# A change to a kernel

A Trainium2 kernel in raw Bass. Each change is traced through the code before it is run; then its result is given, and at the end why.

## The inputs

From the reference program:

~~~python
D_MODEL = 2048
BATCH = 1
SEQ = 256
DEPTH = 1
GRID_W = 64
N_MIXERS = 3
NORM_EPS = 1e-6
NEG_INF = -1e30
DA_HEADS = 8
DA_HEAD_DIM = 128
DA_WIDTH = DA_HEADS * 2 * DA_HEAD_DIM
DA_Q_BLOCK = 128
GLA_HEADS = 4
GLA_KEY_DIM = D_MODEL // 2
GLA_VAL_DIM = D_MODEL
GLA_DK = GLA_KEY_DIM // GLA_HEADS
GLA_DV = GLA_VAL_DIM // GLA_HEADS
GLA_GATE_RANK = 16
GLA_TAU = 16.0
GLA_CHUNK = 64
NA_HEADS = 64
NA_HEAD_DIM = 32
NA_WIDTH = NA_HEADS * NA_HEAD_DIM
NA_ROWS = 8
NA_COLS = 16
MOE_GROUPS = 4
MOE_EXPERTS_PER_GROUP = 8
MOE_EXPERTS = MOE_GROUPS * MOE_EXPERTS_PER_GROUP
MOE_TOP_K = 2
MOE_D_FF = 512
MOE_BLOCK = 128
kernel_name = "hybrid_diffattn_gla_natten_hmoe_encoder"
~~~

The reference program's inputs, by name, type and shape:

~~~text
x: float32 [1, 256, 2048]
c: float32 [1, 2048]
ada_w: float32 [1, 2048, 12288]
ada_b: float32 [1, 12288]
norm1_g: float32 [1, 2048]
norm2_g: float32 [1, 2048]
router_g_w: float32 [1, 2048, 4]
router_g_b: float32 [1, 4]
router_e_w: float32 [1, 2048, 32]
router_e_b: float32 [1, 32]
moe_w_gu: float32 [1, 32, 2048, 1024]
moe_w_d: float32 [1, 32, 512, 2048]
da_w_in: float32 [1, 2048, 6144]
da_w_out: float32 [1, 2048, 2048]
da_lam_q1: float32 [1, 128]
da_lam_k1: float32 [1, 128]
da_lam_q2: float32 [1, 128]
da_lam_k2: float32 [1, 128]
da_subln_g: float32 [1, 256]
gla_w_in: float32 [0, 2048, 6176]
gla_gate_w2_f: float32 [0, 16, 1024]
gla_gate_b_f: float32 [0, 1024]
gla_gate_w2_b: float32 [0, 16, 1024]
gla_gate_b_b: float32 [0, 1024]
gla_norm_g: float32 [0, 512]
gla_w_out: float32 [0, 2048, 2048]
na_w_in: float32 [0, 2048, 6144]
na_rpb: float32 [0, 64, 15, 31]
na_w_out: float32 [0, 2048, 2048]
final_g: float32 [2048]
~~~

## The kernel

This version passes the check below. Parts that the changes do not touch are left out, as marked.

~~~python
import math
from contextlib import ExitStack
import concourse.bass as bass
from concourse import mybir
P = 128
T = 256
TT = T // P
D = 2048
KT = D // P
HEADS, HD = 8, 128
VD = 2 * HD
EXPERTS, GROUPS, PER_GROUP = 32, 4, 8
# ... lines 13 to 19 left out
RUN = 4
EPS = 1e-6
LAM_INIT = 0.8 - 0.6 * math.exp(-0.3 * 0)
# ... lines 23 to 29 left out
ADA_CH = 4
# ... lines 31 to 33 left out
        self.engine, self.sem, self.base, self.n = engine, sem, 0, 0
    def link(self, ins):
        self.n += 1
        ins.then_inc(self.sem, 1)
        self.engine.wait_ge(self.sem, self.base + self.n)
    def start_loop(self, turn, per_turn):
        self.before, self.per_turn = self.base + self.n, per_turn
# ... lines 41 to 44 left out
def encoder_layer(nc, x, c, ada_w, ada_b, norm1_g, norm2_g, router_g_w, router_g_b, router_e_w, router_e_b,
# ... lines 46 to 51 left out
    with ctx:
        def sb(name, shape, dt=f32):
            return ctx.enter_context(nc.sbuf_tensor(name, shape, dt))
        def sem(name):
            return ctx.enter_context(nc.semaphore(name))
# ... lines 57 to 62 left out
        ident = sb("ident", [P, P])
        ones = sb("ones", [P, P])
        before = sb("before", [P, P])
        vcols = sb("vcols", [P, 54])
        adab = sb("adab", [P, 32])
        quads = sb("quads", [P, 80])
# ... lines 69 to 76 left out
        x_tok = region_a[:].rearrange("p (a d) -> p a d", a=TT)
# ... lines 78 to 102 left out
        neg_dist = carve(4608, TT, T)
# ... lines 104 to 110 left out
        raw_vecs, raw_adab = o_norm[:, 0, 0:P], o_norm[:, 1, 0:P]
        raw_quads = carve(3072, RUN * P)
# ... lines 113 to 140 left out
        psum = ctx.enter_context(nc.psum_tensor("psum", [P, 8, 512], f32))
        B_Q, B_K, B_V, B_S, B_AT, B_O, B_MOD = 0, 1, 2, 3, 5, 6, 7
# ... lines 143 to 155 left out
        BLOCK_BANKS = (dict(u=B_AT, s4b22=B_O, a12b21=B_S, s1t1=B_S + 1, a22t4=B_MOD),
                       dict(u=B_S, s4b22=B_S + 1, a12b21=B_O, s1t1=B_AT, a22t4=B_MOD))
        GATE1_BANK = (B_V, B_S, B_S + 1, B_MOD)
        B_G, B_GU, B_HT, B_D = 0, 4, 5, 6
        C_G, N1_G, F_G, SUB_G, LAM = 0, 16, 32, 48, 50
# ... lines 161 to 166 left out
        neg_lam = stat[:, 16:17]
        lam_tmp = stat[:, 17:21]
# ... lines 169 to 174 left out
        w_used = sem("w_used")
        first_loaded = [sem(f"first_loaded{i}") for i in range(3)]
        early_loaded = [sem(f"early_loaded{i}") for i in range(6)]
        pair_loaded = [sem(f"pair_loaded{i}") for i in range(6)]
        early_done, part_done, part_kept, parts_added, rest_done, rest_ready = map(
            sem, ("early_done", "part_done", "part_kept", "parts_added", "rest_done", "rest_ready"))
# ... lines 181 to 188 stand in the diff
        vecs_transposed, cols_ready = sem("vecs_transposed"), sem("cols_ready")
        silu_exp = sem("silu_exp")
        lam_prod, lam_summed, lam_exp = sem("lam_prod"), sem("lam_summed"), sem("lam_exp")
        x_squared, x_root, x_scaled, eps_ready = map(sem, ("x_squared", "x_root", "x_scaled", "eps_ready"))
# ... lines 193 to 197 left out
        s_done, s_read, max_ready, e_done, a_ready = map(sem, ("s_done", "s_read", "max_ready", "e_done", "a_ready"))
        at_done, at_copied, o_done, o_squared, o_mean, o_root, o_rstd, o_normed, ot_done, ot_copied = map(
            sem, ("at_done", "at_copied", "o_done", "o_squared", "o_mean", "o_root", "o_rstd", "o_normed",
                  "ot_done", "ot_copied"))
        last_d, last_o, part_squared, part_gained, scaled = map(
# ... lines 203 to 206 left out
        blocks_ready, t_ready, block_done, block_kept, block_read = map(
# ... lines 208 to 210 left out
        x1_transposed, x1_copied, logits_added, router_scaled, bias_parted, bias_spread, y_started = map(
# ... lines 212 to 269 left out
        spare_halves = ((o_items, ada_ring[:, 1, :]), (gate2, ada_ring[:, 3, :]), (region_a[:, 0:D], region_a[:, D:]),
                        (held[:, 0:D], held[:, D:]))
        HALF_SPARE, half_home = (1, 3), ada_ring[:, 0, :]
        def load_spare(queue, i, halves=(0, 1)):
            m, j = SPARE[i]
            for half in halves:
                dst = spare_halves[i][half]
                queue.dma_start(dst.rearrange("p (j x) -> p j x", j=1), w_gu(m)[:, j:j + 1, D * half:D * (half + 1)])\
# ... lines 278 to 281 left out
        def feature_quad(row, k):
            return row[:, 512 * (k // RUN):512 * (k // RUN + 1)].rearrange("p (q kk) -> p kk q", kk=RUN)[:, k % RUN, :]
        def by_feature(row):
            return row.rearrange("p (q kk) -> p kk q", kk=RUN)
        def by_tile(row):
            return row.rearrange("p (kk q) -> p kk q", kk=RUN)
# ... lines 288 to 290 left out
            return slice(4 * FIRST_WIDE + 8 * n, 4 * FIRST_WIDE + 8 * n + 8)
        def out_chunk(row, ch):
            return by_tile(row[:, 512 * (ch // 2):512 * (ch // 2 + 1)])[:, :, 64 * (ch % 2):64 * (ch % 2) + 64]
# ... lines 294 to 307 stand in the diff
                    rows = w_ada[:, 4 * j:4 * j + 4, :]
                    if b < 2:
                        half = ADA_BLK // 2
                        for i in range(2):
                            at = D * i + half * b
                            sp.dma_start(dst[:, :, half * i:half * (i + 1)], rows[:, :, at:at + half])\
                                .then_inc(ada_loaded[j], 16)
                    else:
                        at = (0 if b % 2 else D) + ADA_BLK * (b // 2)
                        sp.dma_start(dst, rows[:, :, at:at + ADA_BLK]).then_inc(ada_loaded[j], 16)
            def load_early(q):
                for j in range(3):
                    sp.dma_start(half_slot(j, q % 2), w_in[:, 4 * q:4 * q + 4, early_cols(j)])\
                        .then_inc(early_loaded[3 * (q % 2) + j], 16)
# ... lines 322 to 329 stand in the diff
                        .then_inc(pair_loaded[3 * (q % 2) + j], 16)
            load_ada(0)
# ... lines 332 to 340 stand in the diff
            load_ada(5)
            sp.wait_ge(w_used, 1)
            load_early(2)
            load_pair(2)
            load_ada(6)
            load_ada(7)
            sp.wait_ge(w_used, 3)
# ... lines 348 to 354 left out
            by_quad = router_w[:].rearrange("p (j kk) n -> p kk j n", kk=RUN)
            for kk in range(RUN):
                sp.dma_start(by_quad[:, kk, :, 0:GROUPS],
                             router_g_w[0].rearrange("(j p kk) n -> p kk j n", p=P, kk=RUN)[:, kk, :, :])\
                    .then_inc(router_loaded, 16)
                sp.dma_start(by_quad[:, kk, :, GROUPS:],
                             router_e_w[0].rearrange("(j p kk) n -> p kk j n", p=P, kk=RUN)[:, kk, :, :])\
                    .then_inc(router_loaded, 16)
            sp.dma_start(router_b[:, 0:GROUPS], router_g_b[0:1, :].to_broadcast([P, GROUPS])).then_inc(router_loaded, 16)
            sp.dma_start(router_b[:, GROUPS:],
                         router_e_b[0:1, :].to_broadcast([P, EXPERTS])).then_inc(router_loaded, 16)
            for ch in range(OUT_CH):
                n = QKV_CH + ch
                sp.wait_ge(w_used, n - RING + 1)
                sp.dma_start(slot16(n % RING), w_out[:, :, VD * ch:VD * (ch + 1)]).then_inc(w_loaded[n % RING], 16)
                if ch == 5:
                    sp.wait_ge(o_done, HEADS)
                    sp.wait_ge(ada_used, 24 * ADA_CH)
# ... lines 373 to 377 left out
            def load_item(m, e, parts=range(RING), first=0):
                gu, dn = w_gu(e), w_d(e)
                for turn, j in enumerate(parts, first):
                    if isinstance(m, int) and (m, j) in SPARE:
                        continue
                    sp.wait_ge(w_used, slot_free(m, turn))
                    s = moe_slot(m, turn)
                    if isinstance(m, int) and (m, j) == HALF_SPARE:
                        sp.dma_start(ring[:, s, D:].rearrange("p (j x) -> p j x", j=1),
                                     gu[:, j:j + 1, D:]).then_inc(w_loaded[s], 16)
# ... lines 388 to 394 left out
            sp.wait_ge(w_used, QKV_CH + PAIR)
# ... lines 396 to 398 left out
            sp.wait_ge(w_used, MOE_CH0)
            load_spare(sp, 2)
            sp.wait_ge(logits_added, OUT_CH)
            sp.dma_start(half_home.rearrange("p (j x) -> p j x", j=1),
                         w_gu(HALF_SPARE[0])[:, HALF_SPARE[1]:HALF_SPARE[1] + 1, 0:D]).then_inc(half_loaded, 16)
# ... lines 404 to 423 left out
            for q in range(4):
                sp.wait_ge(w_used, slot_free(m, SECOND_DOWN + q // 2))
# ... lines 426 to 434 left out
            store(0, SCALED, D)
            sp.wait_ge(out_ready, 3)
            sp.wait_ge(scaled, 2)
            store(1, 0, D)
            sp.wait_ge(stored, 48)
        @block.gpsimd
        def _(gp):
            step = Chain(gp, consts_step)
            nc.gpsimd.memset(ones[:], 1.0).then_inc(consts_ready, 1)
            step.link(nc.gpsimd.memset(ident[:], 0.0))
            nc.gpsimd.affine_select(out=ident[:], in_=ident[:], compare_op=ALU.not_equal, fill=1.0, base=0,
                                    pattern=[[-1, P]], channel_multiplier=1).then_inc(consts_ready, 1)
            step.link(nc.gpsimd.memset(before[:], 0.0))
            nc.gpsimd.affine_select(out=before[:], in_=before[:], compare_op=ALU.is_ge, fill=1.0, base=0,
                                    pattern=[[-1, P]], channel_multiplier=1).then_inc(consts_ready, 1)
            nc.gpsimd.iota(slot_no[:], pattern=[[1, SLOTS]], base=1, channel_multiplier=0,
# ... lines 451 to 456 stand in the diff
                    gp.dma_start(ada_ring[:, j % ADA_CH, :].rearrange("p (k n) -> p k n", k=2),
                                 w_ada[:, 2 * j:2 * j + 2, bass.ds(n * 2 * ADA_BLK, 2 * ADA_BLK)])\
                        .then_inc(wide_loaded[j % ADA_CH], 16)
            gp.wait_ge(mod_summed, FIRST_WIDE + WIDE - 1)
            gp.dma_start(x_nat, x[0].rearrange("(a p) d -> p a d", p=P)).then_inc(x_again, 16)
            gp.wait_ge(ada_used, 24 * ADA_CH)
            gp.wait_ge(mod_ready, 12)
            nc.gpsimd.tensor_tensor(diag, ident[:].unsqueeze(1).to_broadcast([P, KT, P]),
                                    mod[:, G1:G1 + KT].unsqueeze(2).to_broadcast([P, KT, P]), ALU.mult)\
                .then_inc(diag_ready, 1)
            gp.wait_ge(w_used, MOE_CH0 + RING + 1)
            gp.wait_ge(mod_ready, 24)
            nc.gpsimd.tensor_tensor(diag, ident[:].unsqueeze(1).to_broadcast([P, KT, P]),
                                    mod[:, G2:G2 + KT].unsqueeze(2).to_broadcast([P, KT, P]), ALU.mult)\
                .then_inc(diag_ready, 1)
            gp.wait_ge(gate_spread, 8)
            nc.gpsimd.tensor_tensor(diag, ident[:].unsqueeze(1).to_broadcast([P, KT, P]),
                                    vcols[:, F_G:F_G + KT].unsqueeze(2).to_broadcast([P, KT, P]), ALU.mult)\
                .then_inc(diag_ready, 1)
            gp.wait_ge(tables_ready, 1)
            extra_groups = gp.value_load(extra_i[0:1, EXTRA:EXTRA + 1], min_val=0, max_val=EXTRA // QUAD)
            for q in range(3):
                cols = slice(512 * q, 512 * (q + 1))
                gp.wait_ge(y_added, extra_groups * 8 + (8 * (MAIN - 1) + TT * q + TT))
                nc.gpsimd.tensor_tensor(x_res[:, :, cols], y_acc[:, :, cols],
                                        final_gain[:, cols].unsqueeze(1).to_broadcast([P, TT, 512]), ALU.mult)\
                    .then_inc(part_gained, 1)
# ... lines 484 to 500 stand in the diff
                              start=True, stop=True)
                return last
# ... lines 503 to 509 stand in the diff
            def sum_rows(n):
                pe.wait_ge(ada_used, FIRST_WIDE * ADA_CH + 8 * n + 8)
                pe.wait_ge(mod_ready, FIRST_WIDE + 2 * n)
                for q in range(4):
                    j, kk = q // 2, 2 * (q % 2)
                    last = mm(psum[32 * q:32 * q + 32, B_MOD, 0:2 * P].rearrange("p (kk f) -> p kk f", kk=2), ones[:, 0:32],
                              wide_acc[n % 2][:, 512 * j:512 * (j + 1)].rearrange("p (f kk) -> p kk f", kk=RUN)[:, kk:kk + 2, :],
                              start=True, stop=True)
                last.then_inc(mod_summed, 1)
            def turn_rows(n):
                pe.wait_ge(rows_kept, n + 1)
                for i in range(2):
                    last = nc.tensor.transpose(psum[:, B_MOD, 2 * P + P * i:2 * P + P * (i + 1)],
                                               rows_of(n)[:, P * i:P * (i + 1)], ident[:])
                last.then_inc(mod_turned, 1)
            def sum_both(b):
                pe.wait_ge(ada_used, (b + 2) * ADA_CH)
# ... lines 527 to 538 stand in the diff
                    for a in range(TT):
                        at = (k % 2) * T + a * P
                        last = mm(psum[:, r % 4, at:at + P], x_tok[:, a, P * k:P * (k + 1)], rstd_diag[:, a, :],
                                  start=True, stop=True)
                last.then_inc(x_transposed, 1)
            for _ in range(WARM_H):
                mm(psum[:, B_GU, 0:T], ident[:], x_tok[:, 0, 0:T], start=True, stop=True)
            sum_mod(0, 0)
            def scores(h, par):
# ... lines 548 to 555 left out
                for a in range(TT):
                    if h:
                        pe.wait_ge(s_read, h * 2 + (a - 1))
                    for i in range(2):
                        last = mm(psum[:, B_S + a, T * i:T * (i + 1)], q_t[:, par, i, P * a:P * (a + 1)],
# ... lines 561 to 598 left out
            def qk_product(h, par, j, between=None):
# ... lines 600 to 608 left out
                last.then_inc(w_used, 1)
            def v_product(h, par):
# ... lines 611 to 617 left out
                last.then_inc(w_used, 1)
# ... lines 619 to 638 left out
            def early_part(n, s):
                i, j = EARLY[n]
                k0, k1 = STEPS[s]
                q = k0 // 4
                if s == 0:
                    pe.wait_ge(first_loaded[j], 16)
                else:
                    pe.wait_ge(early_loaded[3 * (q % 2) + j], 16 * (q // 2 + 1))
                for a in range(2):
                    for k in range(k0, k1):
                        if n == 0 and a == 0:
                            pe.wait_ge(h_ready, k + 1)
                        last = product(EARLY_BANK[n], j, half_slot(j, q % 2), k % 4, k, i, a,
                                       start=k == 0 and a == 0, stop=k == KT - 1, skip_group_check=True)
                return last
            def pair_part(q, u):
# ... lines 655 to 658 left out
                for a in range(2):
                    for kk in range(4):
                        last = product(B_S, j, half_slot(3 + j, q % 2), kk, 4 * q + kk, i, a, start=kk == 0, stop=kk == 3)
                last.then_inc(part_done, 1)
            def rest_product(h, j, between=None):
# ... lines 664 to 673 left out
                                       stop=k == KT - 1)
                last.then_inc(rest_done if h == 2 else w_used, 1)
            for n in (0, 1, 4, 5, 2, 3):
                if n == 1:
# ... lines 678 to 687 stand in the diff
                last = early_part(n, 2)
                if n == 5:
                    last.then_inc(w_used, 2)
                    sum_both(4)
                pair_part(1, n)
            for n in range(6):
                last = early_part(n, 3)
                if n == 5:
                    last.then_inc(w_used, 3)
                    sum_both(6)
                pair_part(2, n)
            for n in range(4):
                early_part(n, 4).then_inc(early_done, 1)
            scores(0, 0)
            early_part(4, 4).then_inc(early_done, 1)
            early_part(5, 4).then_inc(w_used, 3)
# ... lines 704 to 734 left out
            def out_part(ch, k0, k1):
# ... lines 736 to 741 left out
                if k1 == KT:
                    last.then_inc(w_used, 1)
# ... lines 744 to 809 left out
            def two_chunks(p):
# ... lines 811 to 820 left out
                if p == 0:
                    pe.wait_ge(gate_ready, 4)
                    pe.wait_ge(bias_parted, 1)
                    mm(psum[:, B_MOD, 0:36], ones[:], bias_part, start=True, stop=True).then_inc(bias_spread, 1)
# ... lines 825 to 848 left out
                block_product(bank["a22t4"], a22, c1, 8).then_inc(w_used, 2)
            two_chunks(0)
            two_chunks(1)
            for i, (a, ch) in enumerate(PAIR_ORDER):
# ... lines 853 to 859 left out
                last.then_inc(w_used if a else pair_done, 1)
# ... lines 861 to 877 left out
            mm(psum[:, B_HT, 32:64], ones[:], chosen[:, 0, :], start=False, stop=True).then_inc(ranked, 1)
            mm(psum[:, B_D + 1, 0:32], ones[:], chosen[:, 0, :], start=True, stop=False)
            mm(psum[:, B_D + 1, 0:32], ones[:], chosen[:, 1, :], start=False, stop=True).then_inc(counted, 1)
            def moe_group(g, first=False, tail=False):
# ... lines 882 to 891 left out
                def last_two():
                    m = g * QUAD + 2
                    for i, turn in ((2, 0), (3, SECOND_GU)):
                        for j in range(4):
# ... lines 896 to 906 left out
                            last.then_inc(w_used, 1)
                        pe.wait_ge(hid_ready, g * QUAD + (i + 1))
                        pe.wait_ge(ht_copied, g * QUAD + i)
                        nc.tensor.transpose(psum[:, B_HT, 0:P], hid_s[3], ident[:]).then_inc(ht_done, 1)
                    pe.wait_ge(o_ready, g * 4 * QUAD + 4)
                    for j in range(2):
# ... lines 913 to 920 left out
                        last.then_inc(w_used, 1)
# ... lines 922 to 952 left out
                for i in range(2 if tail else QUAD):
                    m = g * QUAD + i
                    for j in range(4):
# ... lines 956 to 970 left out
                        for kk in range(4):
                            k = 4 * j + kk
                            row = half_home if halved and kk < 2 else ring[:, s, :]
# ... lines 974 to 979 left out
                        if j < 3:
                            last.then_inc(w_used, 1)
                    last.then_inc(w_used, 1)
# ... lines 983 to 993 left out
                    nc.tensor.transpose(psum[:, B_HT, 0:P], hid_s[3], ident[:]).then_inc(ht_done, 1)
# ... lines 995 to 997 left out
                    for j in (4, 5):
# ... lines 999 to 1006 left out
                        last.then_inc(w_used, 1)
# ... lines 1008 to 1018 left out
                for a in range(TT):
                    for n in range(4):
# ... lines 1021 to 1026 left out
                        mm(psum[:, B_G + n, :], sel_t[:, a, :], o_items[:, 512 * n:512 * (n + 1)],
# ... lines 1028 to 1036 left out
            pe.end_ifs()
            with pe.Fori(1, MAIN - 1) as g:
                moe_group(extra_groups + g)
            moe_group(extra_groups + (MAIN - 1), tail=True)
# ... lines 1041 to 1059 stand in the diff
            act.wait_ge(x_squared, TT)
            A(rstd, ssq, ACT.Sqrt, scale=1.0 / D, bias=eps_col).then_inc(x_root, 1)
            def copy_x(r):
                act.wait_ge(x_transposed, r + 1)
                A(region_b[:, 512 * r:512 * (r + 1)], psum[:, r % 4, :], ACT.Copy).then_inc(x_copied, 1)
            for r in range(8):
                copy_x(r)
            def exps(h):
                for a in range(TT):
                    act.wait_ge(max_ready, h * 2 + (a + 1))
                    for i in range(2):
                        A(prob[:, a, i, :], prob[:, a, i, :], ACT.Exp, bias=neg_max[:, a, i:i + 1],
                          accum_out=den[:, a, i:i + 1]).then_inc(e_done, 1)
            def copy_qkv(h, par, j):
                dst = (q_t, k_t, v_tok)[j][:, par, :, :].rearrange("p a b -> p (a b)")
                n = EARLY.index((h, j)) if h < 2 else None
                if n is None:
                    act.wait_ge(w_used, h * 3 + (j + 1))
                elif n < 5:
                    act.wait_ge(early_done, n + 1)
                else:
                    act.wait_ge(w_used, 9)
                A(dst, psum[:, B_Q + j if n is None else EARLY_BANK[n], :], ACT.Copy,
                  scale=HD ** -0.5 if j == 0 else 1.0).then_inc(qkv_ready, 1)
            def copy_probs(h):
                act.wait_ge(at_done, h + 1)
                A(prob_t.rearrange("p a b c -> p (a b c)"), psum[:, B_AT, :], ACT.Copy).then_inc(at_copied, 1)
            def norm_out(h):
# ... lines 1088 to 1092 left out
                A(omid, omid, ACT.Sqrt).then_inc(o_root, 1)
# ... lines 1094 to 1097 left out
            def copy_out(h):
                act.wait_ge(ot_done, h + 1)
                for half in range(2):
                    A(attn_t[:, bass.ds(h * 2 + half, 1), :].rearrange("p a b -> p (a b)"),
                      psum[:, B_AT, T * half:T * (half + 1)], ACT.Copy,
                      scale=vcols[:, SUB_G + half:SUB_G + half + 1]).then_inc(ot_copied, 1)
# ... lines 1104 to 1119 left out
            def modulate(s):
                act.wait_ge(a1_ready, s + 1)
                act.wait_ge(mod_ready, SHIFTED[s])
                for k in range(*STEPS[s]):
                    A(h_t[:, k, :], h_t[:, k, :], ACT.Identity, scale=a1[:, k:k + 1],
                      bias=mod[:, SH1 + k:SH1 + k + 1]).then_inc(h_ready, 1)
            def keep_part(q, u):
                j, i = u // 2, u % 2
                act.wait_ge(part_done, 6 * q + u + 1)
                if q == 2:
                    act.wait_ge(parts_added, 3)
                A((part_more if q else part_sum)(i, j), psum[:, B_S, :], ACT.Copy, scale=HD ** -0.5 if j == 0 else 1.0)\
                    .then_inc(part_kept, 1)
# ... lines 1133 to 1138 stand in the diff
                        modulate(q + 2)
                    keep_part(q, u)
                if q == 0:
                    modulate(2)
# ... lines 1143 to 1149 stand in the diff
                copy_qkv(h, h, j)
            copy_probs(0)
            exps(1)
            norm_out(0)
# ... lines 1154 to 1166 left out
            def keep_gate1(n, b):
                act.wait_ge(gate_spread, n + 1)
                A(by_feature(gate1[:, 512 * n:512 * (n + 1)]), by_tile(psum[:, b, :]), ACT.Copy).then_inc(gate_ready, 1)
# ... lines 1170 to 1173 left out
            act.wait_ge(x_again, 16)
            act.wait_ge(w_used, QKV_CH)
            for j in range(4):
                for a in range(TT):
                    cols = slice(512 * j, 512 * (j + 1))
                    A(by_tile(x_res[:, a, cols]), by_feature(x_nat[:, a, cols]), ACT.Copy).then_inc(x_turned, 1)
# ... lines 1180 to 1199 left out
            def keep_block(dst, bank, scale=1.0):
                A(dst, psum[:, bank, 0:VD], ACT.Copy, scale=scale).then_inc(block_kept, 1)
            for p in range(2):
# ... lines 1203 to 1213 left out
                act.wait_ge(w_used, QKV_CH + c2 + 1)
# ... lines 1215 to 1222 left out
            A(rstd, rstd, ACT.Sqrt).then_inc(x1_root, 1)
            act.wait_ge(shifted, 1)
            A(rt_exp_in, rt_exp_in, ACT.Exp).then_inc(route_exp, 1)
            act.wait_ge(shifted, 2)
            A(rt_gap, rt_gap, ACT.Exp).then_inc(route_exp, 1)
            def keep_spread(vec, first_spread, by_quads):
                for n in range(4):
# ... lines 1230 to 1233 left out
                    A(dst, src, ACT.Copy).then_inc(gate_ready, 1)
            def moe_group(g, first=False, tail=False):
                for i in range(QUAD):
                    m = g * QUAD + i
                    if tail and i == 3:
                        act.wait_ge(w_used, (g * QUAD + 2) * RING + (MOE_CH0 + SECOND_GU + 4))
                    else:
                        act.wait_ge(w_used, m * RING + (MOE_CH0 + 4))
                    A(hid_s[0], psum[:, B_GU, 0:P], ACT.Exp, scale=-1.0).then_inc(gate_exp, 1)
                    if i == 0:
                        act.wait_ge(selt_done, g + 1)
                        A(sel_t.rearrange("p a b -> p (a b)"), psum[:, B_HT, 0:T], ACT.Copy).then_inc(selt_copied, 1)
                    act.wait_ge(ht_done, m + 1)
                    dst = hid_t2 if tail and i == 3 else hid_t
                    A(dst.rearrange("p a b -> p (a b)"), psum[:, B_HT, 0:P], ACT.Copy).then_inc(ht_copied, 1)
                    if first and i == 1:
                        act.wait_ge(w_used, MOE_CH0 + RING + 2)
                        A(region_a[:].rearrange("p (j q kk) -> p j kk q", j=TT * 4, kk=RUN),
                          region_b[:].rearrange("p (j kk q) -> p j kk q", j=TT * 4, kk=RUN), ACT.Copy).then_inc(y_started, 1)
# ... lines 1253 to 1268 left out
            A(stat[:, 44:45], stat[:, 43:44], ACT.Sqrt).then_inc(act_step, 1)
            for q in range(4):
                for a in range(TT):
# ... lines 1272 to 1274 left out
                    A(sq_junk, y_acc[:, a, 512 * q:512 * (q + 1)], ACT.Square,
                      accum_out=ssq8[:, a, q:q + 1]).then_inc(part_squared, 1)
            act.wait_ge(x2_mean, 1)
            A(rstd, rstd, ACT.Sqrt).then_inc(x2_root, 1)
            act.wait_ge(fin_step, 1)
            act.wait_ge(part_gained, 3)
            A(x_res[:, 0, SCALED:1536], x_res[:, 0, SCALED:1536], ACT.Copy, scale=rstd[:, 0:1]).then_inc(scaled, 1)
            A(x_res[:, 1, 0:1536], x_res[:, 1, 0:1536], ACT.Copy, scale=rstd[:, 1:2]).then_inc(scaled, 1)
        @block.vector
        def _(dve):
            v = nc.vector
# ... lines 1286 to 1311 stand in the diff
                    dve.wait_ge(mod_summed, b - 3)
                acc_b = acc_of(b)
                for kk in range(4):
                    k = 4 * j + kk
# ... lines 1316 to 1324 left out
                dve.wait_ge(ada_used, b * ADA_CH + (j + 1))
            def wide_chunk(at):
                n, j = at // 8 - FIRST_WIDE // 2, at % 8
                dve.wait_ge(wide_loaded[j % ADA_CH], 16 * (2 * n + j // ADA_CH + 1))
                if j == 0 and n:
                    dve.wait_ge(mod_summed, 6 if n == 1 else FIRST_WIDE + n - 1)
                row = wide_acc[n % 2]
                for i in range(2):
                    k = 2 * j + i
                    w = ada_ring[:, j % ADA_CH, 1024 * i:1024 * (i + 1)]
# ... lines 1335 to 1343 left out
            def keep_mod(n):
# ... lines 1345 to 1347 left out
                v.tensor_tensor(by_row(mod[:, tile_columns(n)]),
                                psum[:, B_MOD, 2 * P:].rearrange("p (i q r) -> p i q r", i=2, q=4)[:, :, :, 0],
                                by_row(quads[:, 8 * n:8 * n + 8]), ALU.add).then_inc(mod_ready, 2)
            def keep_first(b):
                def by_vec(t, at):
                    return t[:, 0:2 * KT].rearrange("p (s k) -> p s k", s=2)[:, :, at]
                src = psum[:, B_MOD, 4 * (b % 2):4 * (b % 2) + 4]
                dve.wait_ge(mod_summed, b + 1)
                if b < 2:
                    at = slice(2 * b, 2 * b + 2)
                    v.tensor_tensor(by_vec(mod, at), src.rearrange("p (s k) -> p s k", s=2), by_vec(adab, at), ALU.add)\
                        .then_inc(mod_ready, 1)
                else:
                    at = slice(4 * (b // 2), 4 * (b // 2) + 4)
                    vec = SH1 if b % 2 else SC1
                    v.tensor_tensor(mod[:, vec + at.start:vec + at.stop], src, adab[:, vec + at.start:vec + at.stop],
# ... lines 1364 to 1367 left out
                v.scalar_tensor_tensor(out=a1[:, at], in0=mod[:, SC1 + at.start:SC1 + at.stop], scalar=1.0,
                                       in1=vcols[:, N1_G + at.start:N1_G + at.stop],
                                       op0=ALU.add, op1=ALU.mult).then_inc(a1_ready, 1)
            def add_parts():
                for n in range(3):
                    at = slice(1024 * n, 1024 * (n + 1))
# ... lines 1374 to 1379 stand in the diff
            for a in range(TT):
                v.tensor_scalar(rstd_diag[:, a, :], ident[:], rstd[:, a:a + 1], None, ALU.mult).then_inc(x_scaled, 1)
            for j in range(1, ADA_CH):
                ada_chunk(0, 0, j)
            keep_first(0)
            for b in range(1, 8):
                for j in range(ADA_CH):
# ... lines 1387 to 1392 stand in the diff
                if b == 5:
                    dve.wait_ge(part_kept, 12)
                    add_parts()
            def add_bias(h):
                step.link(v.tensor_scalar(neg_dist, neg_dist, 0.5, None, ALU.mult))
                for a in range(TT):
# ... lines 1399 to 1401 left out
                    v.tensor_tensor(prob[:, a, :, :], psum[:, B_S + a, :].rearrange("p (i k) -> p i k", i=2),
                                    neg_dist[:, a:a + 1, :].to_broadcast([P, 2, T]), ALU.add).then_inc(s_read, 1)
                    dve.wait_ge(s_read, h * 2 + (a + 1))
                    v.reduce_max(neg_max[:, a, :], prob[:, a, :, :], X, negate=True).then_inc(max_ready, 1)
            def combine(h):
                for a in range(TT):
                    dve.wait_ge(e_done, h * 4 + (2 * a + 2))
                    step.link(v.reciprocal(rden[:, a, :], den[:, a, :]))
                    step.link(v.tensor_tensor(rden[:, a, 1:2], rden[:, a, 1:2], neg_lam, ALU.mult))
# ... lines 1411 to 1418 left out
            def chunks(first, n):
                for at in range(first, first + n):
                    wide_chunk(at)
            def keep_rest(h, j):
                if h == 2:
                    dve.wait_ge(rest_done, j + 1)
                else:
                    dve.wait_ge(w_used, 10 + j)
# ... lines 1427 to 1485 left out
            v.tensor_tensor(s4, a12, s2, ALU.subtract).then_inc(blocks_ready, 1)
# ... lines 1487 to 1490 left out
            dve.wait_ge(router_loaded, 160)
# ... lines 1492 to 1498 left out
            def add_chunk(ch):
                cols = slice(VD * ch, VD * (ch + 1))
                dve.wait_ge(w_used, QKV_CH + ch + 1)
# ... lines 1502 to 1515 left out
            def two_chunks(p):
# ... lines 1517 to 1524 left out
                v.tensor_tensor(b11, b12, b11, ALU.subtract).then_inc(t_ready, 1)
                made(1)
                v.tensor_tensor(b12, b22, b12, ALU.subtract).then_inc(t_ready, 1)
                made(2)
                dve.wait_ge(block_done, 6 * p + 2)
                v.tensor_tensor(b22, b22, b11, ALU.subtract).then_inc(t_ready, 1)
# ... lines 1531 to 1539 left out
                v.tensor_tensor(b21, b22, b21, ALU.subtract).then_inc(t_ready, 1)
# ... lines 1541 to 1564 left out
            for i, (a, ch) in enumerate(PAIR_ORDER):
# ... lines 1566 to 1568 left out
                else:
                    dve.wait_ge(w_used, QKV_CH + ch + 1)
# ... lines 1571 to 1577 left out
            v.tensor_scalar(rstd, ssq, 1.0 / D, EPS, ALU.mult, ALU.add).then_inc(x1_mean, 1)
# ... lines 1579 to 1605 left out
            v.tensor_tensor(rt_gap, r_e2, r_e1, ALU.subtract).then_inc(shifted, 1)
# ... lines 1607 to 1668 left out
            def moe_group(g, tab, first_group=False, tail=False):
# ... lines 1670 to 1702 left out
                for i in range(QUAD):
# ... lines 1704 to 1711 left out
                    if tail and i == 3:
                        i = 2
                        dve.wait_ge(w_used, (g * QUAD + 2) * RING + (MOE_CH0 + FIRST_DOWN + 2))
                    else:
                        dve.wait_ge(w_used, m * RING + (MOE_CH0 + 6))
# ... lines 1717 to 1772 left out
            v.tensor_scalar(rstd, ssq, 1.0 / D, EPS, ALU.mult, ALU.add).then_inc(x2_mean, 1)
# ... lines 1774 to 1799 left out
~~~

## The check

Each version is built for the chip and then run in the instruction-level simulator with its race detector on. The run must end, and the outputs must be finite and agree with the reference within bounds. A version can fail by a data race, a semaphore race, a deadlock, NaN or inf, wrong values, a read of memory that it has not written, or a refusal by the build. The simulator fills memory that was never written with NaN and refuses most reads of bytes that still belong to an earlier tile.

## Change 1, to the kernel above

~~~diff
--- before.py
+++ after.py
@@ -181,8 +181,9 @@
         ada_loaded = [sem(f"ada_loaded{i}") for i in range(ADA_CH)]
         wide_loaded = [sem(f"wide_loaded{i}") for i in range(ADA_CH)]
         ada_used = sem("ada_used")
-        vecs_loaded, x_loaded, router_loaded, x_again = map(sem, ("vecs_loaded", "x_loaded", "router_loaded",
-                                                                  "x_again"))
+        c_loaded, c_transposed, first_vecs_loaded = map(sem, ("c_loaded", "c_transposed", "first_vecs_loaded"))
+        vecs_loaded, router_loaded, x_again = map(sem, ("vecs_loaded", "router_loaded", "x_again"))
+        x_loaded = [sem(f"x_loaded{a}") for a in range(TT)]
         consts_step, consts_ready = sem("consts_step"), sem("consts_ready")
         dist_ready, spare_ready = sem("dist_ready"), sem("spare_ready")
         dve_step, act_step = sem("dve_step"), sem("act_step")
@@ -294,14 +295,15 @@
         block = ctx.enter_context(nc.Block())
         @block.sync
         def _(sp):
-            sp.dma_start(x_tok, x[0].rearrange("(a p) d -> p a d", p=P)).then_inc(x_loaded, 16)
+            for a in range(TT):
+                sp.dma_start(x_tok[:, a, :], x[0, P * a:P * (a + 1), :]).then_inc(x_loaded[a], 16)
             def load_head(h, par):
                 for j in range(3):
                     sp.wait_ge(w_used, h * 3 + (j - RING + 1))
                     sp.dma_start(slot16(3 * par + j), w_in[:, :, bass.ds(h * VD + D * j, VD)])\
                         .then_inc(w_loaded[3 * par + j], 16)
-            def load_ada(b):
-                for j in range(ADA_CH):
+            def load_ada(b, chunks=range(ADA_CH)):
+                for j in chunks:
                     if b:
                         sp.wait_ge(ada_used, b * ADA_CH + (j - ADA_CH + 1))
                     dst = ada_ring[:, j, :].rearrange("p (k n) -> p k n", k=4)
@@ -322,8 +324,8 @@
             def load_first(k, loaded):
                 for j in range(3):
                     sp.dma_start(half_slot(j, 0)[:, k:k + 2, :], w_in[:, k:k + 2, early_cols(j)]).then_inc(loaded[j], 16)
-            def load_pair(q):
-                for j in range(3):
+            def load_pair(q, matrices=range(3)):
+                for j in matrices:
                     if q == 2:
                         sp.wait_ge(part_done, 2 * j + 2)
                     sp.dma_start(half_slot(3 + j, q % 2), w_in[:, 4 * q:4 * q + 4, pair_cols(j)])\
@@ -332,9 +334,14 @@
             load_first(0, first_loaded)
             load_ada(1)
             load_first(2, early_loaded)
-            load_pair(0)
-            load_ada(2)
-            load_ada(3)
+            load_ada(2, (0,))
+            load_pair(0, (0,))
+            load_ada(2, (1, 2))
+            load_pair(0, (1,))
+            load_ada(2, (3,))
+            load_ada(3, (0,))
+            load_pair(0, (2,))
+            load_ada(3, (1, 2, 3))
             load_early(1)
             load_pair(1)
             load_ada(4)
@@ -451,6 +458,11 @@
                            allow_small_or_imprecise_dtypes=True).then_inc(consts_ready, 1)
             nc.gpsimd.iota(neg_dist, pattern=[[P, TT], [-1, T]], base=0, channel_multiplier=1,
                            allow_small_or_imprecise_dtypes=True).then_inc(dist_ready, 1)
+            for row, vec, n in ((F_G, final_g, KT), (SUB_G, da_subln_g[0], 2), (LAM, da_lam_q1[0], 1),
+                                (LAM + 1, da_lam_q2[0], 1), (LAM + 2, da_lam_k1[0], 1), (LAM + 3, da_lam_k2[0], 1)):
+                gp.dma_start(raw_vecs[row:row + n, :], vec.rearrange("(k p) -> k p", p=P)).then_inc(vecs_loaded, 16)
+            gp.dma_start(raw_quads[0:16, :], ada_b[0, 2 * D:].rearrange("(j q) -> j q", q=512)).then_inc(vecs_loaded, 16)
+            gp.dma_start(raw_quads[16:20, :], norm2_g[0].rearrange("(j q) -> j q", q=512)).then_inc(vecs_loaded, 16)
             with gp.Fori(FIRST_WIDE // 2, FIRST_WIDE // 2 + WIDE) as n:
                 for j in range(8):
                     gp.wait_ge(ada_used, n * 8 + (j - ADA_CH + 1))
@@ -484,17 +496,19 @@
         @block.tensor
         def _(pe):
             mm = nc.tensor.matmul
-            pe.wait_ge(vecs_loaded, 176)
-            pe.wait_ge(consts_ready, 4)
-            nc.tensor.transpose(psum[:, B_MOD, 0:54], raw_vecs[0:54, :], ident[0:54, 0:54])\
-                .then_inc(vecs_transposed, 1)
-            nc.tensor.transpose(psum[:, B_MOD, 128:160], raw_adab[0:32, :], ident[0:32, 0:32])
-            for kk in range(RUN):
-                last = nc.tensor.transpose(psum[:, B_MOD, 256 + 32 * kk:276 + 32 * kk],
-                                           feature_quad(raw_quads[0:20, :], kk), ident[0:20, 0:20])
-            last.then_inc(vecs_transposed, 1)
-            pe.wait_ge(lam_prod, 1)
-            mm(psum[:, B_O, 0:2], ones[:], lam_tmp[:, 0:2], start=True, stop=True).then_inc(lam_summed, 1)
+            pe.wait_ge(c_loaded, 16)
+            pe.wait_ge(consts_ready, 2)
+            nc.tensor.transpose(psum[:, B_MOD, 0:KT], raw_vecs[C_G:C_G + KT, :], ident[0:KT, 0:KT])\
+                .then_inc(c_transposed, 1)
+            def transpose_vecs():
+                pe.wait_ge(first_vecs_loaded, 32)
+                pe.wait_ge(vecs_loaded, 128)
+                nc.tensor.transpose(psum[:, B_S, 0:54], raw_vecs[0:54, :], ident[0:54, 0:54])
+                nc.tensor.transpose(psum[:, B_S, 128:160], raw_adab[0:32, :], ident[0:32, 0:32])
+                for kk in range(RUN):
+                    last = nc.tensor.transpose(psum[:, B_S, 256 + 32 * kk:276 + 32 * kk],
+                                               feature_quad(raw_quads[0:20, :], kk), ident[0:20, 0:20])
+                last.then_inc(vecs_transposed, 1)
             def sum_into(par, src):
                 for j in range(4):
                     last = mm(psum[:, B_MOD, 4 * par + j:4 * par + j + 1], src[:, P * j:P * (j + 1)], ones[:, 0:1],
@@ -503,7 +517,7 @@
             def sum_mod(b, par):
                 pe.wait_ge(ada_used, b * ADA_CH + ADA_CH)
                 if b == 0:
-                    pe.wait_ge(cols_ready, 2)
+                    pe.wait_ge(cols_ready, 1)
                 else:
                     pe.wait_ge(mod_ready, b)
                 sum_into(par, acc_of(b)).then_inc(mod_summed, 1)
@@ -527,12 +541,15 @@
                 pe.wait_ge(mod_ready, b)
                 sum_into(0, acc_of(b))
                 sum_into(1, acc_of(b + 1)).then_inc(mod_summed, 2)
-            pe.wait_ge(x_loaded, 16)
+            pe.wait_ge(x_loaded[0], 16)
+            transpose_vecs()
             for _ in range(WARM_X):
                 mm(psum[:, B_GU, 0:T], ident[:], x_tok[:, 0, 0:T], start=True, stop=True)
             for r in range(8):
                 if r == 0:
                     pe.wait_ge(x_scaled, 2)
+                if r == 3:
+                    pe.wait_ge(cols_ready, 3)
                 if r >= 4:
                     pe.wait_ge(x_copied, r - 3)
                 for k in (2 * r, 2 * r + 1):
@@ -678,10 +695,17 @@
                     pe.wait_ge(x_copied, 8)
                 early_part(n, 0)
             sum_mod(1, 1)
+            pe.wait_ge(lam_prod, 1)
+            mm(psum[:, B_S, 0:2], ones[:], lam_tmp[:, 0:2], start=True, stop=True).then_inc(lam_summed, 1)
+            for n in range(3):
+                early_part(n, 1)
             for n in range(6):
-                last = early_part(n, 1)
-                if n == 5:
-                    last.then_inc(w_used, 1)
+                if n < 3:
+                    last = early_part(3 + n, 1)
+                    if n == 2:
+                        last.then_inc(w_used, 1)
+                if n == 0:
+                    pe.wait_ge(lam_exp, 1)
                 pair_part(0, n)
             sum_both(2)
             for n in range(6):
@@ -1041,19 +1065,14 @@
         @block.scalar
         def _(act):
             A = nc.scalar.activation
-            for row, v, n in ((C_G, c[0], KT), (N1_G, norm1_g[0], KT), (F_G, final_g, KT),
-                              (SUB_G, da_subln_g[0], 2), (LAM, da_lam_q1[0], 1), (LAM + 1, da_lam_q2[0], 1),
-                              (LAM + 2, da_lam_k1[0], 1), (LAM + 3, da_lam_k2[0], 1)):
-                act.dma_start(raw_vecs[row:row + n, :], v.rearrange("(k p) -> k p", p=P)).then_inc(vecs_loaded, 16)
-            act.dma_start(raw_adab[0:32, :], ada_b[0, 0:2 * D].rearrange("(k p) -> k p", p=P)).then_inc(vecs_loaded, 16)
-            act.dma_start(raw_quads[0:16, :], ada_b[0, 2 * D:].rearrange("(j q) -> j q", q=512)).then_inc(vecs_loaded, 16)
-            act.dma_start(raw_quads[16:20, :], norm2_g[0].rearrange("(j q) -> j q", q=512)).then_inc(vecs_loaded, 16)
+            act.dma_start(raw_vecs[C_G:C_G + KT, :], c[0].rearrange("(k p) -> k p", p=P)).then_inc(c_loaded, 16)
+            act.dma_start(raw_vecs[N1_G:N1_G + KT, :], norm1_g[0].rearrange("(k p) -> k p", p=P))\
+                .then_inc(first_vecs_loaded, 16)
+            act.dma_start(raw_adab[0:32, :], ada_b[0, 0:2 * D].rearrange("(k p) -> k p", p=P)).then_inc(first_vecs_loaded, 16)
             act.wait_ge(cols_ready, 1)
             A(silu_c[:], vcols[:, C_G:C_G + KT], ACT.Exp, scale=-1.0).then_inc(silu_exp, 1)
-            act.wait_ge(lam_summed, 1)
-            A(lam_tmp[:, 2:4], psum[:, B_O, 0:2], ACT.Exp).then_inc(lam_exp, 1)
-            act.wait_ge(x_loaded, 16)
             for a in range(TT):
+                act.wait_ge(x_loaded[a], 16)
                 A(region_b[:, D * a:D * (a + 1)], x_tok[:, a, :], ACT.Square,
                   accum_out=ssq[:, a:a + 1]).then_inc(x_squared, 1)
             act.wait_ge(eps_ready, 1)
@@ -1133,6 +1152,8 @@
             act.wait_ge(x_copied, 8)
             modulate(0)
             modulate(1)
+            act.wait_ge(lam_summed, 1)
+            A(lam_tmp[:, 2:4], psum[:, B_S, 0:2], ACT.Exp).then_inc(lam_exp, 1)
             for q in range(3):
                 for u in range(6):
                     if u == 5 and q:
@@ -1143,7 +1164,7 @@
             def keep_rows(n):
                 act.wait_ge(mod_summed, FIRST_WIDE + n + 1)
                 A(rows_of(n), psum[:, B_MOD, 0:2 * P], ACT.Copy).then_inc(rows_kept, 1)
-            act.wait_ge(cols_ready, 3)
+            act.wait_ge(cols_ready, 4)
             for h, j in EARLY:
                 if (h, j) == (1, 0):
                     exps(0)
@@ -1286,26 +1307,31 @@
             v.memset(stat[:, 42:45], 1.0).then_inc(spare_ready, 1)
             v.memset(eps_col, EPS).then_inc(eps_ready, 1)
             step = Chain(dve, dve_step)
-            dve.wait_ge(vecs_transposed, 2)
-            v.tensor_copy(vcols[:], psum[:, B_MOD, 0:54]).then_inc(cols_ready, 1)
-            step.link(v.tensor_copy(adab[:], psum[:, B_MOD, 128:160]))
-            v.tensor_copy(quads[:].rearrange("p (j kk) -> p kk j", kk=RUN),
-                          psum[:, B_MOD, 256:384].rearrange("p (kk j) -> p kk j", kk=RUN)[:, :, 0:20]).then_inc(cols_ready, 1)
+            dve.wait_ge(c_transposed, 1)
+            v.tensor_copy(vcols[:, C_G:C_G + KT], psum[:, B_MOD, 0:KT]).then_inc(cols_ready, 1)
             dve.wait_ge(cols_ready, 1)
-            v.tensor_tensor(lam_tmp[:, 0:2], vcols[:, LAM:LAM + 2], vcols[:, LAM + 2:LAM + 4], ALU.mult)\
-                .then_inc(lam_prod, 1)
             dve.wait_ge(silu_exp, 1)
             step.link(v.tensor_scalar_add(silu_c[:], silu_c[:], 1.0))
             step.link(v.reciprocal(silu_c[:], silu_c[:]))
             step.link(v.tensor_tensor(silu_c[:], silu_c[:], vcols[:, C_G:C_G + KT], ALU.mult))
-            v.tensor_scalar(vcols[:, SUB_G:SUB_G + 2], vcols[:, SUB_G:SUB_G + 2], 1.0 - LAM_INIT, None, ALU.mult)\
-                .then_inc(cols_ready, 1)
-            dve.wait_ge(dist_ready, 1)
-            step.link(v.scalar_tensor_tensor(out=neg_dist, in0=neg_dist, scalar=-1.0, in1=neg_dist, op0=ALU.mult,
-                                             op1=ALU.min))
-            dve.wait_ge(lam_exp, 1)
-            step.link(v.tensor_tensor(neg_lam, lam_tmp[:, 3:4], lam_tmp[:, 2:3], ALU.subtract))
-            step.link(v.tensor_scalar_add(neg_lam, neg_lam, -LAM_INIT))
+            def keep_vecs():
+                dve.wait_ge(vecs_transposed, 1)
+                step.link(v.tensor_copy(vcols[:, N1_G:], psum[:, B_S, N1_G:54]))
+                v.tensor_copy(adab[:], psum[:, B_S, 128:160]).then_inc(cols_ready, 1)
+                v.tensor_copy(quads[:].rearrange("p (j kk) -> p kk j", kk=RUN),
+                              psum[:, B_S, 256:384].rearrange("p (kk j) -> p kk j", kk=RUN)[:, :, 0:20]).then_inc(cols_ready, 1)
+                dve.wait_ge(cols_ready, 3)
+                v.tensor_tensor(lam_tmp[:, 0:2], vcols[:, LAM:LAM + 2], vcols[:, LAM + 2:LAM + 4], ALU.mult)\
+                    .then_inc(lam_prod, 1)
+            def make_lam():
+                v.tensor_scalar(vcols[:, SUB_G:SUB_G + 2], vcols[:, SUB_G:SUB_G + 2], 1.0 - LAM_INIT, None, ALU.mult)\
+                    .then_inc(cols_ready, 1)
+                dve.wait_ge(dist_ready, 1)
+                step.link(v.scalar_tensor_tensor(out=neg_dist, in0=neg_dist, scalar=-1.0, in1=neg_dist, op0=ALU.mult,
+                                                 op1=ALU.min))
+                dve.wait_ge(lam_exp, 1)
+                step.link(v.tensor_tensor(neg_lam, lam_tmp[:, 3:4], lam_tmp[:, 2:3], ALU.subtract))
+                step.link(v.tensor_scalar_add(neg_lam, neg_lam, -LAM_INIT))
             def ada_chunk(b, par, j):
                 dve.wait_ge(ada_loaded[j], 32 * (b + 1) if b < 2 else 16 * b + 48)
                 if j == 0 and b >= 4:
@@ -1374,6 +1400,7 @@
                     sums = region_a[:, 512:3584][:, at]
                     v.tensor_tensor(sums, sums, held[:, at], ALU.add).then_inc(parts_added, 1)
             ada_chunk(0, 0, 0)
+            keep_vecs()
             dve.wait_ge(x_root, 1)
             step.link(v.reciprocal(rstd, rstd))
             dve.wait_ge(consts_ready, 4)
@@ -1387,6 +1414,7 @@
                     ada_chunk(b, b % 2, j)
                 if b == 1:
                     keep_first(1)
+                    make_lam()
                 if b % 2 and b > 1:
                     keep_first(b - 1)
                     keep_first(b)
~~~

### Trace

1. The diff, in order.
   - Semaphores: `x_loaded` becomes a list; `c_loaded`, `c_transposed` and `first_vecs_loaded` are new.
   - SP: x is loaded in two DMAs; `load_ada` and `load_pair` take subsets, and their calls are interleaved.
   - Pool: eight small DMAs on `vecs_loaded`, into `raw_vecs` and `raw_quads`.
   - PE head: transpose of c into B_MOD; `transpose_vecs` into B_S (bank 3); `consts_ready` wait 4 becomes 2; `sum_mod(0)` waits `cols_ready` 1.
   - PE: `x_loaded[0]` only, a `cols_ready` 3 wait at r == 3, lambda matmul moved from B_O to B_S, early parts of step 1 reordered, `lam_exp` wait before the first `pair_part`.
   - ACT: three DMAs remain; the lambda Exp comes after `modulate(1)`; x waits split; `cols_ready` 3 becomes 4.
   - DVE: the head is split into the c copy, `keep_vecs` and `make_lam`.

2. DMA counts. The Pool loop has 6 entries plus 2 quad loads: 8 × 16 = 128, equal to `pe.wait_ge(vecs_loaded, 128)`. ACT gives 16 to `c_loaded` and 32 to `first_vecs_loaded`; both waits ask for the full total, so no partial completion can satisfy them. Rows: c 0–15, norm1 16–31, final 32–47, subln 48–49, lambda 50–53. `raw_vecs[0:54]` is fully written, c having been waited for earlier on PE. `raw_adab` 0–31 and `raw_quads` 0–19 are covered. Row ranges are disjoint between queues.

3. Is `consts_ready` 2 enough? Pool increments in order: ones 1, ident 2, before 3, slot_no 4. The early PE work reads ident and ones only. A later read of `before` follows `pe.wait_ge(x_scaled, 2)`, and DVE makes those increments after `dve.wait_ge(consts_ready, 4)`. Closed transitively.

4. B_MOD at the start. PE writes columns 0:16, DVE copies them and raises `cols_ready` to 1. `sum_mod(0, 0)` overwrites 0:4 only after `cols_ready` 1, and the vectors no longer use this bank. No bank overlap.

5. B_S at the start. `transpose_vecs` writes bank 3. DVE reads 0:54 (its part from 16, 38 columns into `vcols[:, 16:]`, also 38), linked; then adab gives `cols_ready` 2 and quads gives 3. PE's x products for r = 0, 1, 2 use banks 0, 1, 2. At r = 3 `pe.wait_ge(cols_ready, 3)` precedes the write of bank 3. All three reads are finished by then, the first through its link. At r = 7 the `x_copied` 4 wait covers the same bank.

6. Same-engine reads on DVE. The product reads vcols after the link and after `cols_ready` 3. `keep_first` reads adab after that wait, and the quads copy is covered too. `make_lam` scales SUB_G in place and gives `cols_ready` 4; ACT waits for 4 before its attention copies. The norm1 gains are in vcols before `keep_first(0)` uses them.

7. x in halves. PE waits for `x_loaded[0]`, yet its products read `x_tok[:, 1]`. ACT waits `x_loaded[1]` before the second Square; `x_squared` 2, `x_root`, the DVE diagonals and `x_scaled` 2 follow. The warm matmuls read a = 0 only. Ordered.

8. Can the lambda chain deadlock? `keep_vecs` needs PE's transposes, which need DMAs that wait for nothing on DVE. Next DVE makes the diagonals, block 0 and block 1. PE runs step 0 after `modulate(0)`, then `sum_mod(1, 1)`, which gives `mod_summed` 2. DVE does `keep_first(1)` and then stops in `make_lam` at `lam_exp`. PE has `lam_prod` already, and gives `lam_summed`. ACT reaches its Exp after `modulate(1)`, which needs what `keep_first(0)` and `keep_first(1)` have made, since blocks 0 and 1 each bring two columns of shift and scale. SHIFTED is not printed, but columns 0:4 of both vectors exist after block 1. Nothing in this chain waits for DVE's block 2, so it does not close on itself.

9. B_S for lambda. `pe.wait_ge(x_copied, 8)` precedes the matmul in PE order, so ACT has finished reading bank 3. ACT's Exp reads it; PE meanwhile runs early parts. Could an early part use bank 3? Its accumulations stay open while `pair_part` writes B_S with starts and `scores(0, 0)` uses it, so the printed use keeps it separate. `pe.wait_ge(lam_exp, 1)` precedes `pair_part(0, 0)`. Each pair product starts its own group, so stale written-bits are cleared.

10. Step 1 reordering. Early parts 0, 1, 2 run, then 3, 4, 5 with n = 0, 1, 2. `w_used` rises to 1 after part 5, when no early product still needs half 0. `load_early(2)` overwrites only that. `load_pair(2)` still waits for `part_done` 2, 4, 6. The total of `w_used` is unchanged.

11. SP order. `load_ada(2, (0,))` waits `ada_used` 5, chunks 1 and 2 wait 6 and 7, chunk 3 waits 8. `load_ada(3, (0,))` waits 9, which is DVE's first block 2 chunk, after `make_lam`. The lambda chain needs `first_loaded` and ada blocks 0 and 1, all issued before. Pair matrix 2 comes after that wait, and only `pair_part(0, 4)` and the next need it; DVE's chunk needs neither. Last trip: chunk 3 of block 3 waits 12, and block 2 is loaded. Each slot's DMA order is kept, so the counts 16·b + 48 hold (80 for block 2).

12. Removed waits and aliases. ACT's Square of x into region_b formerly followed `lam_summed`, and `ada_chunk(0, 0, 0)` formerly followed all the transposes. Could either overwrite raw vectors before PE reads them? The carved area reaches at least 5120 columns, while region_b is used as 4096, so Square's target looks separate. The definitions of `acc_of` and `carve` are left out, so the accumulator's address cannot be checked; no printed line shows an overlap. The neg_dist change still waits for `dist_ready` and comes before `add_bias`.

13. Weighing: no fault is certain. The riskiest new access is the shared use of B_S; `cols_ready` 3 at r = 3 closes its first half, and `lam_exp` before `pair_part(0, 0)` its second. The residue is the unseen accumulator address, where an overlap would be a data race. The forecast is a pass.

Verdict before the run: it passes the check (chance of passing: 83 in 100).

### Result

The version passed the check. It also gave the right result on a Trainium2 chip.

## Why change 1 passed

A near version failed with a semaphore race:

~~~text
SemaphoreRace: Activation (I-4494) waits for semaphore $146 x_loaded >= 16, which can be met by SP (I-52) (incremented it to 16) and also by SP (I-53) (incremented it to 32): on hardware the wait may pass after either.
~~~

From that version to this one:

~~~diff
--- before.py
+++ after.py
@@ -183,6 +183,6 @@
         ada_used = sem("ada_used")
         c_loaded, c_transposed, first_vecs_loaded = map(sem, ("c_loaded", "c_transposed", "first_vecs_loaded"))
-        vecs_loaded, x_loaded, router_loaded, x_again = map(sem, ("vecs_loaded", "x_loaded", "router_loaded",
-                                                                  "x_again"))
+        vecs_loaded, router_loaded, x_again = map(sem, ("vecs_loaded", "router_loaded", "x_again"))
+        x_loaded = [sem(f"x_loaded{a}") for a in range(TT)]
         consts_step, consts_ready = sem("consts_step"), sem("consts_ready")
         dist_ready, spare_ready = sem("dist_ready"), sem("spare_ready")
@@ -297,5 +297,5 @@
         def _(sp):
             for a in range(TT):
-                sp.dma_start(x_tok[:, a, :], x[0, P * a:P * (a + 1), :]).then_inc(x_loaded, 16)
+                sp.dma_start(x_tok[:, a, :], x[0, P * a:P * (a + 1), :]).then_inc(x_loaded[a], 16)
             def load_head(h, par):
                 for j in range(3):
@@ -542,5 +542,5 @@
                 sum_into(0, acc_of(b))
                 sum_into(1, acc_of(b + 1)).then_inc(mod_summed, 2)
-            pe.wait_ge(x_loaded, 16)
+            pe.wait_ge(x_loaded[0], 16)
             transpose_vecs()
             for _ in range(WARM_X):
@@ -1073,5 +1073,5 @@
             A(silu_c[:], vcols[:, C_G:C_G + KT], ACT.Exp, scale=-1.0).then_inc(silu_exp, 1)
             for a in range(TT):
-                act.wait_ge(x_loaded, 16 * (a + 1))
+                act.wait_ge(x_loaded[a], 16)
                 A(region_b[:, D * a:D * (a + 1)], x_tok[:, a, :], ACT.Square,
                   accum_out=ssq[:, a:a + 1]).then_inc(x_squared, 1)
~~~

The delicate place is the split of x into two DMAs. Both are issued by SP with no wait between them, and consumers wait for each half separately. The line that keeps this right is `x_loaded = [sem(f"x_loaded{a}") for a in range(TT)]`: each semaphore receives one DMA's 16, so `act.wait_ge(x_loaded[a], 16)` has only one source.

In the near version both loads added 16 to one `x_loaded`. The message names I-52 bringing it to 16, I-53 bringing it to 32, and Activation's I-4494 waiting for 16, which is the first turn of `act.wait_ge(x_loaded, 16 * (a + 1))`. PE's `pe.wait_ge(x_loaded, 16)` had the same form; the message does not name it.

The message states the rule: on hardware the wait may pass after either increment. The Trainium skill's page on DMA gives the cause: up to 16 engines finish independently, so a later transfer's increments can fill an earlier one's count. Such a wait could pass before half 0 has fully landed. Harm on a chip is not run. The single full load of the kernel before the change, one DMA waited for with 16, was protected by having no second source.

The trace in hindsight. The forecast was right. Step 7 covers the deciding place: it pairs the x waits with their halves, but ends at "Ordered" without saying that separate semaphores make those waits sound. Step 2 applies the full-total argument only to the vector loads.



Step 9 infers that early parts avoid bank 3, since `EARLY_BANK` is left out. Step 8 leans on unprinted `SHIFTED`. Step 12 leaves the accumulator's address open, and its "looks separate" for Square's target is a guess about `carve`. The passing run settles these for the race detector, and it shows that the lambda chain of step 8 does not deadlock.

To carry over. When one DMA is split into parts that consumers wait for separately, check that each part in flight has its own semaphore, or that every wait asks for the full total of the parts sharing one, or that each increment a wait does not count is ordered after that wait or after the increments it counts.
